# A change to a kernel

A Trainium2 kernel in Tile for eight cores. Each change is traced through the code before it is run; then its result is given, and at the end why.

## The inputs

From the reference program:

~~~python
D_MODEL = 2048
BATCH = 1
SEQ = 256
DEPTH = 1
GRID_W = 64
CTX_LEN = 256
MIX_WIDTH = D_MODEL
RWKV_WIDTH = D_MODEL // 2
RWKV_HEAD = 64
RWKV_HEADS = RWKV_WIDTH // RWKV_HEAD
W_LORA = 64
A_LORA = 64
G_LORA = 128
GMLP_WIDTH = MIX_WIDTH - RWKV_WIDTH
GMLP_GROUPS = 16
GMLP_GROUP = GMLP_WIDTH // GMLP_GROUPS
CHUNK = 128
D_FF = 5632
N_MOD = 9
RWKV_IN = 3 * RWKV_WIDTH + W_LORA + A_LORA + G_LORA
IN_WIDTH = RWKV_IN + 2 * GMLP_WIDTH
RWKV_SPLITS = (RWKV_WIDTH, 2 * RWKV_WIDTH, 3 * RWKV_WIDTH,
               3 * RWKV_WIDTH + W_LORA, 3 * RWKV_WIDTH + W_LORA + A_LORA)
ALPHA = (2.0 * DEPTH) ** 0.25
BETA = (8.0 * DEPTH) ** -0.25
LN_EPS = 1e-5
GN_EPS = 64e-5
kernel_name = "hymba_rwkv7_gmlp_macaron_deepnorm_dit"
_first_inputs = setup_float32
_narrow_inputs = setup_float32
~~~

The reference program's inputs, by name, type and shape, before any split over the cores:

~~~text
x: bfloat16 [1, 256, 2048]
c: bfloat16 [1, 2048]
ctx: bfloat16 [1, 256, 2048]
c_ctx: bfloat16 [2048]
w_ada: bfloat16 [1, 2048, 18432]
b_ada: bfloat16 [1, 18432]
ln_g: bfloat16 [1, 3, 2048]
ln_b: bfloat16 [1, 3, 2048]
ffn_a_wi: bfloat16 [1, 2048, 11264]
ffn_a_wo: bfloat16 [1, 5632, 2048]
ffn_b_wi: bfloat16 [1, 2048, 11264]
ffn_b_wo: bfloat16 [1, 5632, 2048]
w_in: bfloat16 [1, 2048, 5376]
mu_shift: bfloat16 [1, 3328]
w0: bfloat16 [1, 2, 1024]
w_up: bfloat16 [1, 2, 64, 1024]
a0: bfloat16 [1, 2, 1024]
a_up: bfloat16 [1, 2, 64, 1024]
g_up: bfloat16 [1, 128, 1024]
k_k: bfloat16 [1, 1024]
k_a: bfloat16 [1, 1024]
r_k: bfloat16 [1, 16, 64]
gn_g: bfloat16 [1, 1024]
gn_b: bfloat16 [1, 1024]
gm_ln_g: bfloat16 [1, 1024]
gm_ln_b: bfloat16 [1, 1024]
gm_ws: bfloat16 [1, 16, 128, 128]
gm_bs: bfloat16 [1, 16, 128]
w_out: bfloat16 [1, 2048, 2048]
~~~

## The kernel

This version passes the check below.

~~~python
import ml_dtypes
import numpy as np
import concourse.bass as bass
from concourse import mybir
OP = mybir.AluOpType
AF = mybir.ActivationFunctionType
BF = mybir.dt.bfloat16
F32 = mybir.dt.float32
RG = [list(range(8))]
ALPHA = 2.0 ** 0.25
LN_EPS = 1e-5
GN_EPS = 64e-5
LOGW = -0.5 * float(np.exp(-0.5))
GELU_C = 0.7978845608028654
D = 2048
FF = 704
T = 256
def input_shard_spec():
    return {}
def _consts():
    p = np.arange(128)
    ident = np.eye(128)
    block = (p[:, None] // 64 == p[None, :] // 64) * 1.0
    a = p % 64
    j = np.arange(64)
    pre = (a[:, None] < j[None, :]) * 1.0
    post = (a[:, None] > j[None, :]) * 1.0
    eq = (a[:, None] == j[None, :]) * 1.0
    masks = [np.concatenate([pre, post], 1), np.concatenate([pre + eq, post + eq], 1)]
    lv = []
    for s in range(6):
        same = (a[:, None] >> (s + 1)) == (j[None, :] >> (s + 1))
        up_p = ((a[:, None] >> s) & 1) == 1
        up_j = ((j[None, :] >> s) & 1) == 1
        lv.append((same & up_p & ~up_j, same & ~up_p & up_j))
    for low, upp in lv:
        masks.append(np.concatenate([low, upp], 1) * 1.0)
    masks.append(np.concatenate([lv[0][1], lv[0][0]], 1) * 1.0)
    cls = [(p % 4 == q) for q in range(4)] + [(p % 2 == 0), (p % 2 == 1)]
    cls = np.stack(cls, 1) * 1.0
    sel = np.zeros((128, 128))
    sel[0, :64] = 1
    sel[1, 64:] = 1
    arr = np.concatenate([ident, block, eq, cls, np.zeros((128, 2)), sel, ident - block / 64], 1)
    return arr.astype(ml_dtypes.bfloat16), np.concatenate(masks, 1).astype(ml_dtypes.bfloat16)
def kernel(tc, ins, outs):
    nc = tc.nc
    V, S, G, PE = nc.vector, nc.scalar, nc.gpsimd, nc.tensor
    psp = nc.sync.partition_id()
    pact = nc.scalar.partition_id()
    pdve = nc.vector.partition_id()
    SYNC = mybir.DependencyInfo(mybir.DependencyClass.Sync, mybir.DependencyReason.DATA)
    ET = mybir.EngineType
    with tc.sbuf_pool(name="sb", bufs=1) as pool, tc.psum_pool(name="ps", bufs=1) as pp, \
            tc.manual_schedule(engines={ET.PE, ET.DVE, ET.Activation}):
        def st(name, shape, dt=BF, tag=None, bufs=None):
            kw = {}
            if tag:
                kw["tag"] = tag
            if bufs:
                kw["bufs"] = bufs
            return pool.tile(shape, dt, name=name, **kw)
        cnt = [0]
        def ps(tag, bufs, shape=(128, 512), dt=F32):
            cnt[0] += 1
            return pp.tile(list(shape), dt, name=f"ps{cnt[0]}", tag=tag, bufs=bufs)
        def pf():
            return ps("ffn", 2)
        def pd():
            return ps("dn", 2)
        def p1(dt=F32, n=512):
            return ps("s1", 4, (128, n), dt)
        def mm(out, lhsT, rhs, start, stop):
            PE.matmul(out, lhsT, rhs, start=start, stop=stop, skip_group_check=True)
        def tt(eng, out, a, b, op):
            eng.tensor_tensor(out, a, b, op=op)
        def after(a, b):
            tc.add_manual_dep(a.ins, b.ins.name, SYNC, reason="order")
        def xchg(out, in_, stream=None, **kw):
            with tc.collective(replica_groups=RG, shared_outs=[out], sems=1, stream=stream) as cc:
                (recv,) = cc.sems
                inc = cc.remote_dma_broadcast_einops(out, in_, remote_sem=recv, **kw)
                cc.wait_inc(recv, inc, acquire=[out])
                return cc.last_trigger
        def xchg2(outs_, in_, compute, **kw):
            with tc.collective(replica_groups=RG, shared_outs=outs_, sems=2) as cc:
                incs = []
                for half in range(2):
                    yield from compute(half)
                    incs.append(cc.remote_dma_broadcast_einops(outs_[half], in_(half), remote_sem=cc.sems[half], **kw))
                for half in range(2):
                    cc.wait_inc(cc.sems[half], incs[half], acquire=[outs_[half]])
        def run(g, label=None):
            for x in g:
                if label is not None and x == label:
                    return
        def weave(main, filler, every=1, label=None):
            n = 0
            for x in main:
                if label is not None and x == label:
                    return
                n += 1
                if n % every == 0:
                    next(filler, None)
        recent = []
        depth = [2]
        def ld(out, in_):
            i = nc.sync.dma_start(out=out, in_=in_)
            if len(recent) >= depth[0]:
                after(i, recent[-depth[0]])
            recent.append(i)
            return i
        carr, marr = _consts()
        NCC = carr.shape[1]
        cdram = nc.inline_tensor(carr, name="kconsts")
        mdram = nc.inline_tensor(marr, name="kmasks")
        cst = st("cst", [128, NCC])
        S.dma_start(out=cst[:], in_=cdram[:, :])
        ident = cst[:, 0:128]
        block = cst[:, 128:256]
        i64 = cst[:, 256:320]
        cls = cst[:, 320:326]
        sel2 = cst[0:2, 328:456]
        center = cst[:, 456:584]
        cT = st("cT", [128, 2, 16])
        S.dma_start(out=cT[:, 0, :], in_=ins["c"][0].rearrange("(p k) -> p k", k=16))
        S.dma_start(out=cT[:, 1, :], in_=ins["c_ctx"].rearrange("(p k) -> p k", k=16))
        wada_v = ins["w_ada"][0].rearrange("(p k) n -> p k n", k=16)
        wada = {}
        def load_wada(j):
            ts_ = []
            for kh in range(2):
                if j < 5:
                    t = st(f"wada{j}{kh}", [128, 8, 256], tag="wada", bufs=4)
                else:
                    t = st(f"wada{j}{kh}", [128, 8, 256], tag=f"w{'gu'[j % 2]}{(j - 5) // 2}{kh}")
                ld(t[:], wada_v[:, kh * 8:kh * 8 + 8, bass.ds(psp * 256 + j * 2048, 256)])
                ts_.append(t)
            wada[j] = ts_
        xin = {}
        def load_x(s):
            xin[s] = st(f"in_{s}", [128, 2, D], tag="in", bufs=2)
            for b in range(2):
                ld(xin[s][:, b], ins[s][0][b * 128:b * 128 + 128, :])
        bada = st("bada", [18, 128])
        bview = ins["b_ada"][0].rearrange("(j n) -> j n", j=9)
        for i in range(2):
            S.dma_start(out=bada[i * 9:i * 9 + 9, :], in_=bview[:, bass.ds(pact * 256 + i * 128, 128)])
        load_wada(0)
        load_wada(1)
        load_x("x")
        def load_wi(nm, grps):
            wi = ins[f"ffn_{nm}_wi"][0].rearrange("(k p) n -> p k n", p=128)
            w = {}
            for grp in grps:
                for kh in range(2):
                    ks = slice(kh * 8, kh * 8 + 8)
                    if grp < 2:
                        for q, off in (("g", 0), ("u", 5632)):
                            w[q, grp, kh] = st(f"w{q}{nm}{grp}{kh}", [128, 8, 256], tag=f"w{q}{grp}{kh}")
                            ld(w[q, grp, kh][:], wi[:, ks, bass.ds(psp * FF + off + grp * 256, 256)])
                    else:
                        t = st(f"wt{nm}{kh}", [128, 8, 384], tag=f"wt{kh}")
                        ld(t[:, :, 0:192], wi[:, ks, bass.ds(psp * FF + 512, 192)])
                        ld(t[:, :, 192:256], wi[:, ks, bass.ds(psp * FF + 5632 + 640, 64)])
                        ld(t[:, :, 256:384], wi[:, ks, bass.ds(psp * FF + 5632 + 512, 128)])
                        w["t", kh] = t
            return w
        def load_wo(nm):
            wo = ins[f"ffn_{nm}_wo"][0]
            o = []
            for kt in range(6):
                t = st(f"wo{nm}{kt}", [128, D], tag=f"wo{kt}")
                n = 128 if kt < 5 else 64
                if n == 64:
                    G.memset(t[64:128, :], 0.0)
                ld(t[0:n, :], wo[bass.ds(psp * FF + kt * 128, n), :])
                o.append(t)
            return o
        wA = load_wi("a", (0,))
        winv = ins["w_in"][0].rearrange("(k p) n -> p k n", p=128)
        win = {}
        def load_win(nm):
            off = {"wag": 3072, "k": 1024, "v": 2048, "r": 0, "u": 3328, "v2": 4352}[nm]
            if nm == "wag":
                win[nm] = st("win_wag", [128, 16, 256], tag="in", bufs=2)
                for kh in range(2):
                    ks = slice(kh * 8, kh * 8 + 8)
                    ld(win[nm][:, ks], winv[:, ks, off:off + 256])
            elif nm in ("u", "v2"):
                if "uv" not in win:
                    win["uv"] = st("win_uv", [128, 16, 256], tag="in", bufs=2)
                o = 0 if nm == "u" else 128
                win[nm] = win["uv"][:, :, o:o + 128]
                for kh in range(2):
                    ks = slice(kh * 8, kh * 8 + 8)
                    ld(win[nm][:, ks], winv[:, ks, bass.ds(psp * 128 + off, 128)])
            else:
                win[nm] = st(f"win_{nm}", [128, 16, 128], tag="wada", bufs=4)
                for kh in range(2):
                    ks = slice(kh * 8, kh * 8 + 8)
                    ld(win[nm][:, ks], winv[:, ks, bass.ds(psp * 128 + off, 128)])
        smask = st("smask", [128, 4, 64])
        G.memset(smask[:], 1.0)
        G.memset(smask[:, :, 0:1], 0.0)
        onesb = st("onesb", [128, 128])
        G.memset(onesb[:], 1.0 / D)
        epsc = st("epsc", [128, 2], F32)
        G.memset(epsc[:, 0:1], LN_EPS / ALPHA ** 2)
        G.memset(epsc[:, 1:2], GN_EPS)
        epg = st("epg", [128, 1], F32)
        G.memset(epg[:], 4.0 * LN_EPS)
        bT_ps = ps("s1", 4, (128, 18), BF)
        PE.transpose(bT_ps[:], bada[:], ident[0:18, 0:18])
        bT = st("bT", [128, 18], F32)
        V.tensor_copy(bT[:], bT_ps[:])
        prT = st("prT", [128, 160], F32)
        hb = st("hb", [128, 4], F32)
        kac = st("kac", [128, 2], F32)
        def params():
            prT_ps = ps("s1", 4, (128, 160), BF)
            PE.transpose(prT_ps[:, 0:64], prm[:], ident[0:64, 0:64])
            PE.transpose(prT_ps[:, 64:160], lnp[:], ident[0:96, 0:96])
            V.tensor_copy(prT[:], prT_ps[:])
            V.tensor_scalar_mul(hb[:], prT[:, 35:39], 0.5)
            V.tensor_scalar_mul(kac[:, 0:1], col(40), 0.5)
            V.tensor_scalar(kac[:, 1:2], col(40), -0.5, 1.0, op0=OP.mult, op1=OP.add)
        def col(r):
            return prT[:, r:r + 1]
        def lng(l):
            return prT[:, 64 + l * 16:64 + l * 16 + 16]
        def lnb(l):
            return prT[:, 112 + l * 16:112 + l * 16 + 16]
        cth = st("cth", [128, 32], F32)
        S.activation(cth[:], cT[:].rearrange("p a k -> p (a k)"), AF.Tanh, scale=0.5)
        cs1 = st("cs1", [128, 32], F32)
        V.scalar_tensor_tensor(cs1[:], cth[:], 1.0, cT[:].rearrange("p a k -> p (a k)"), op0=OP.add, op1=OP.mult)
        csb = st("csb", [128, 2, 16])
        V.tensor_scalar_mul(csb[:].rearrange("p a k -> p (a k)"), cs1[:], 0.5)
        prm = st("prm", [64, 128])
        G.memset(prm[:], 0.0)
        def prow(r0, ap):
            S.dma_start(out=prm[r0:r0 + ap.shape[0], :], in_=ap)
        mu3 = ins["mu_shift"][0][0:3072].rearrange("(m n) -> m n", m=3)
        prow(30, mu3[:, bass.ds(pact * 128, 128)])
        prow(33, ins["mu_shift"][0][3072:3328].rearrange("(m n) -> m n", m=2))
        prow(35, ins["w0"][0][:, bass.ds(pact * 128, 128)])
        prow(37, ins["a0"][0][:, bass.ds(pact * 128, 128)])
        for r, nm in ((39, "k_k"), (40, "k_a"), (42, "gn_g"), (43, "gn_b"), (18, "gm_ln_g"), (19, "gm_ln_b")):
            prow(r, ins[nm][0:1, bass.ds(pact * 128, 128)])
        prow(41, ins["r_k"].rearrange("a h n -> a (h n)")[:, bass.ds(pact * 128, 128)])
        lnp = st("lnp", [96, 128])
        for n, nm in enumerate(("ln_g", "ln_b")):
            S.dma_start(out=lnp[n * 48:n * 48 + 48, :], in_=ins[nm][0].rearrange("l (k p) -> (l k) p", p=128))
        modF = st("modF", [128, 9, 2, 16], F32)
        def do_mods(js, behind=None, late=False):
            n = len(js)
            own = st(f"mo{js[0]}", [128, n, 2, 2], F32)
            for jj, j in enumerate(js):
                pm = p1()
                for i in range(2):
                    for k in range(16):
                        mm(pm[:, i * 2:i * 2 + 2], wada[j][k // 8][:, k % 8, i * 128:i * 128 + 128], csb[:, :, k], k == 0, k == 15)
                bj = bT[:].rearrange("p (i j) -> p i j", j=9)[:, :, j:j + 1]
                i_ = V.tensor_tensor(own[:, jj], pm[:, 0:4].rearrange("p (i s) -> p i s", s=2), bj.broadcast_to([128, 2, 2]), op=OP.add)
                if behind is not None:
                    after(i_, behind)
                if j % 3 == 1:
                    V.tensor_scalar_add(own[:, jj], own[:, jj], 1.0)
            al = st(f"ma{js[0]}", [128, 8, n, 2, 2], F32)
            xchg(al[:], own[:], stream="mods", repeat="R p j i s -> S p R j i s")
            if late:
                return lambda: spread(js, al)
            spread(js, al)
        def spread(js, al):
            for jj, j in enumerate(js):
                for i in range(2):
                    V.tensor_copy(modF[:, j].rearrange("p s (r i) -> p s r i", i=2)[:, :, :, i],
                                  al[:, :, jj, i, :].rearrange("p r s -> p s r"))
        xT = {}
        xres = {}
        def do_transposes(s):
            xT[s] = st(f"xT_{s}", [128, 16, T], tag=f"h_{s}")
            for k in range(0, 16, 2):
                pt = ps("s1", 4, (128, 2, T), BF)
                for kk in range(2):
                    for b in range(2):
                        PE.transpose(pt[:, kk, b * 128:b * 128 + 128], xin[s][:, b, (k + kk) * 128:(k + kk + 1) * 128], ident)
                if k % 4 == 0:
                    V.tensor_copy(xT[s][:, k:k + 2, :], pt[:])
                else:
                    S.copy(xT[s][:, k:k + 2, :], pt[:])
            xres[s] = st(f"xres_{s}", [128, 16, 32], tag=f"xres_{s}")
            V.tensor_copy(xres[s][:], xT[s][:, :, bass.ds(pdve * 32, 32)])
        def modulate0(s):
            si = 0 if s == "x" else 1
            for k in range(16):
                V.tensor_scalar(xT[s][:, k, :], xT[s][:, k, :], modF[:, 1, si, k:k + 1],
                                modF[:, 0, si, k:k + 1], op0=OP.mult, op1=OP.add)
            return lambda k: xT[s][:, k, :].rearrange("p (r t) -> p r t", t=32)
        def silu_mul(nm, f, pq, n):
            a = st(f"act_{nm}{f}", [128, T], tag=f"act{f}", bufs=2 if f < 2 else 1)
            th = st(f"th_{nm}{f}", [128, T], F32, tag="th", bufs=2)
            up = pq[:, 256:512] if n == 128 else pq[64:128, 0:256]
            if n < 128:
                G.memset(a[n:128, :], 0.0)
            S.activation(th[0:n], pq[0:n, 0:256], AF.Tanh, scale=0.5)
            V.scalar_tensor_tensor(th[0:n], th[0:n], 1.0, pq[0:n, 0:256], op0=OP.add, op1=OP.mult)
            tt(V, a[0:n], th[0:n], up, OP.mult)
            return a
        def r3(ap):
            return ap.rearrange("p (r t) -> p r t", t=32)
        def up_pair(w, h, nm, grp, acts):
            pqs = [pf(), pf()]
            for kh in range(2):
                for f in range(2):
                    for half, q in enumerate("gu"):
                        for k in range(8):
                            if k == 4:
                                yield
                            mm(r3(pqs[f][:, half * 256:half * 256 + 256]), w[q, grp, kh][:, k, f * 128:f * 128 + 128],
                               h(kh * 8 + k), kh == 0 and k == 0 and half == 0, kh == 1 and k == 7)
                        yield
                    if kh == 1:
                        acts.append(silu_mul(nm, grp * 2 + f, pqs[f], 128))
            yield "pair"
        def up_last(w, h, nm, acts):
            pq = pf()
            for half in range(2):
                for k in range(16):
                    mm(r3(pq[:, half * 256:half * 256 + 256]), w["t", k // 8][:, k % 8, half * 256:half * 256 + 128], h(k), k == 0, k == 15)
                    if k % 4 == 3:
                        yield
            acts.append(silu_mul(nm, 4, pq, 128))
            pq = pf()
            for k in range(16):
                mm(r3(pq[:, 0:256]), w["t", k // 8][:, k % 8, 128:256], h(k), k == 0, k == 15)
                if k % 4 == 3:
                    yield
            acts.append(silu_mul(nm, 5, pq, 64))
            yield
        def up(w, h, nm, acts):
            yield from up_pair(w, h, nm, 0, acts)
            yield from up_pair(w, h, nm, 1, acts)
            yield from up_last(w, h, nm, acts)
        def down(o, acts, gate, nm, hs, got):
            part = st(f"part_{nm}", [128, 2, 8, 8, 32], tag=f"h_{hs}")
            got += [st(f"got_{nm}{half}", [128, 8, 8, 32], tag=f"got{half}") for half in range(2)]
            def compute(half):
                for d2 in range(4):
                    pq = pd() if d2 % 2 else pf()
                    for q in range(2):
                        dt_ = half * 8 + d2 * 2 + q
                        n = len(acts)
                        for kt in range(n):
                            mm(pq[:, q * 256:q * 256 + 256], o[kt][:, dt_ * 128:dt_ * 128 + 128], acts[kt][:], kt == 0, kt == n - 1)
                    for q in range(2):
                        dt_ = half * 8 + d2 * 2 + q
                        dst = part[:, half, :, d2 * 2 + q, :]
                        src = r3(pq[:, q * 256:q * 256 + 256])
                        if q == 0:
                            S.activation(dst, src, AF.Copy, scale=gate[:, dt_:dt_ + 1])
                        else:
                            V.tensor_scalar_mul(dst, src, gate[:, dt_:dt_ + 1])
                    yield
            yield from xchg2([g[:] for g in got], lambda half: part[:, half], compute, rearrange="R p S d t -> S p R d t")
        last_gate = [None]
        def gates(m, si, f, nm):
            gt = st(f"gt_{nm}", [128, 16], F32)
            last_gate[0] = V.tensor_scalar_mul(gt[:], modF[:, 3 * m + 2, si, :], f / ALPHA)
            return gt
        def bt_(ap, n=16):
            return ap.unsqueeze(2).broadcast_to([128, n, 32])
        def bm_(ap, n=16):
            return ap.unsqueeze(1).broadcast_to([128, n, 32])
        def lnorm(got, res, nm, out):
            y = st(f"y_{nm}", [128, 16, 32], F32, tag="m_lw")
            yb = st(f"yb_{nm}", [128, 16, 2, 32], tag="m_ex")
            stp = p1()
            for half in range(2):
                hs = slice(half * 8, half * 8 + 8)
                pq = p1()
                for r in range(8):
                    mm(pq[:, 0:256], ident, got[half][:, r].rearrange("p d t -> p (d t)"), r == 0, r == 7)
                tt(V, y[:, hs], r3(pq[:, 0:256]), res[:, hs], OP.add)
                S.activation(yb[:, hs, 1, :], y[:, hs], AF.Square)
                V.tensor_copy(yb[:, hs, 0, :], y[:, hs])
                yield
            for k in range(16):
                mm(stp[:, 0:64], onesb[:], yb[:, k].rearrange("p a t -> p (a t)"), k == 0, k == 15)
            yield
            sm = st(f"sm_{nm}", [128, 4, 32], F32, tag="sm")
            V.tensor_copy(sm[:, 0], stp[:, 0:32])
            tt(V, sm[:, 2], sm[:, 0], sm[:, 0], OP.mult)
            tt(V, sm[:, 1], stp[:, 32:64], sm[:, 2], OP.subtract)
            S.activation(sm[:, 2], sm[:, 1], AF.Ln, bias=epsc[:, 0:1])
            S.activation(sm[:, 3], sm[:, 2], AF.Exp, scale=-0.5)
            for half in range(2):
                hs = slice(half * 8, half * 8 + 8)
                tt(V, y[:, hs], y[:, hs], bm_(sm[:, 0], 8), OP.subtract)
                if half == 1:
                    yield
            for half in range(2):
                hs = slice(half * 8, half * 8 + 8)
                tt(V, y[:, hs], y[:, hs], bm_(sm[:, 3], 8), OP.mult)
                out.append(y[:, hs])
                yield
        def affine_coef(l, si, nm, m):
            ab = st(f"ab_{nm}", [128, 2, 16], F32)
            tt(V, ab[:, 0], lng(l), modF[:, 3 * m + 1, si, :], OP.mult)
            tt(V, ab[:, 1], lnb(l), modF[:, 3 * m + 1, si, :], OP.mult)
            tt(V, ab[:, 1], ab[:, 1], modF[:, 3 * m, si, :], OP.add)
            return ab
        def ln_next(got, res, nm0, ab, hs_, nm, out):
            own = st(f"ho_{nm}", [128, 16, 32], tag="ho")
            tm = st(f"tm_{nm}", [128, 16, 32], F32, tag="m_cf")
            h = st(f"h_{nm}", [128, 2, 8, 8, 32], tag=f"h_{hs_}")
            zs = []
            ln = lnorm(got, res, nm0, zs)
            def compute(half):
                for _ in ln:
                    yield
                    if len(zs) > half:
                        break
                hs = slice(half * 8, half * 8 + 8)
                tt(V, tm[:, hs], zs[half], bt_(ab[:, 0, hs], 8), OP.mult)
                tt(V, own[:, hs], tm[:, hs], bt_(ab[:, 1, hs], 8), OP.add)
                yield
            yield from xchg2([h[:, 0], h[:, 1]], lambda half: own[:, half * 8:half * 8 + 8], compute, repeat="R p d t -> S p R d t")
            out["z"] = zs
            out["h"] = lambda k: h[:, k // 8, :, k % 8, :]
            yield
        def residual(z, l, nm):
            res = st(f"res_{nm}", [128, 16, 32], F32, tag="resx")
            for half in range(2):
                hs = slice(half * 8, half * 8 + 8)
                tt(G, res[:, hs], z[half], bt_(lng(l)[:, hs], 8), OP.mult)
            tt(G, res[:], res[:], bt_(lnb(l)), OP.add)
            return res
        diag = {}
        def make_diag(nm, row, kinds):
            t = st(f"dg_{nm}_{len(kinds)}", [128, 5, 128], tag=f"dg_{nm}")
            om = st(f"om_{nm}_{len(kinds)}", [128, len(kinds) + 1], F32)
            V.tensor_scalar(om[:, 0:1], col(row), -1.0, 1.0, op0=OP.mult, op1=OP.add)
            for n, q in enumerate(kinds):
                tt(V, om[:, n + 1:n + 2], col(row), cls[:, q:q + 1], OP.mult)
            for n in range(len(kinds) + 1):
                G.tensor_scalar(t[:, n, :], ident, om[:, n:n + 1], None, op0=OP.mult)
            return t
        rows = {"r": 30, "k": 31, "v": 32, "wa": 33, "g": 34}
        diags = {}
        def diags_x():
            for nm in ("wa", "k", "v", "r", "g"):
                diags[nm, "x"] = make_diag(nm, rows[nm], (0, 1, 2, 3))
        def diags_ctx():
            for nm in ("wa", "k", "v"):
                diags[nm, "ctx"] = make_diag(nm, rows[nm], (4, 5))
        do_mods((0, 1))
        do_transposes("x")
        params()
        diags_x()
        hx0 = modulate0("x")
        depth[0] = 3
        wA.update(load_wi("a", (1,)))
        load_x("ctx")
        wA.update(load_wi("a", (2,)))
        load_wada(2)
        woA = load_wo("a")
        load_wada(3)
        load_wada(4)
        ax, ac, gotx, gotc = [], [], [], []
        upx, upc = up(wA, hx0, "ax", ax), None
        run(upx, "pair")
        do_transposes("ctx")
        run(upx, "pair")
        hc0 = modulate0("ctx")
        run(upx)
        do_mods((2,))
        upc = up(wA, hc0, "ac", ac)
        run(upc, "pair")
        run(down(woA, ax, gates(0, 0, 0.25, "ax"), "ax", "x", gotx))
        do_mods((3, 4), last_gate[0])
        depth[0] = 2
        mks = st("mks", [128, 9, 2, 64])
        ld(mks[:].rearrange("p m d j -> p (m d j)"), mdram[:, :])
        def mask(i, n):
            return mks[:, i].unsqueeze(2).broadcast_to([128, 2, n, 64])
        wup = st("wup", [128, 2, 128])
        aup = st("aup", [128, 2, 128])
        gup = st("gup", [128, 128])
        G.memset(wup[:], 0.0)
        G.memset(aup[:], 0.0)
        ld(wup[0:64], ins["w_up"][0].rearrange("d l n -> l d n")[:, :, bass.ds(psp * 128, 128)])
        ld(aup[64:128], ins["a_up"][0].rearrange("d l n -> l d n")[:, :, bass.ds(psp * 128, 128)])
        ld(gup[:], ins["g_up"][0][:, bass.ds(psp * 128, 128)])
        for nm in ("wag", "k", "v", "r", "u", "v2"):
            load_win(nm)
        depth[0] = 1
        for j in (5, 6, 7, 8):
            load_wada(j)
        wsn = st("wsn", [128, 2, 128])
        ld(wsn[:], ins["gm_ws"][0].rearrange("g p q -> p g q")[:, bass.ds(psp * 2, 2), :])
        bs2 = st("bs2", [2, 128])
        ld(bs2[:], ins["gm_bs"][0][bass.ds(psp * 2, 2), :])
        ab1x = affine_coef(0, 0, "1x", 1)
        ab1c = affine_coef(0, 1, "1c", 1)
        for _ in range(10):
            next(upc)
        LX = {}
        weave(ln_next(gotx, xres["x"], "ax", ab1x, "x", "1x", LX), upc)
        run(upc)
        run(upc)
        h1x = LX["h"]
        def proj(h, nm):
            pq = pd()
            w = win["wag" if nm in ("wa", "g") else nm]
            off = 128 if nm == "g" else 0
            for k in range(16):
                mm(r3(pq[:, 0:256]), w[:, k, off:off + 128], h(k), k == 0, k == 15)
            return pq
        def pad_of(pq, nm, s):
            if s == "x":
                pad = st(f"pad_{nm}{s}", [128, 6, 66], tag="pad", bufs=3)
                G.memset(pad[:], 0.0)
                S.copy(pad[:, 1:5, 1:65], pq[:, 0:256].rearrange("p (r c) -> p r c", c=64))
                return [pad[:, 1:5, 1:65], pad[:, 1:5, 0:64], pad[:, 1:5, 2:66], pad[:, 0:4, 1:65], pad[:, 2:6, 1:65]]
            pad = st(f"pad_{nm}{s}", [128, 258], tag="pad", bufs=3)
            G.memset(pad[:], 0.0)
            S.copy(pad[:, 1:257], pq[:, 0:256])
            return [pad[:, 1:257], pad[:, 0:256], pad[:, 2:258]]
        def shift(views, nm, s):
            o = p1()
            dg = diags[nm, s]
            for n, v in enumerate(views):
                dst = o[:, 0:256].rearrange("p (r c) -> p r c", c=64) if s == "x" else o[:, 0:256]
                mm(dst, dg[:, n, :], v, n == 0, n == len(views) - 1)
            return o[:, 0:256]
        def bc2(ap):
            return ap.unsqueeze(1).broadcast_to([128, 2, T])
        def fl(t):
            return t.rearrange("p d t -> p (d t)")
        def prep(h, s, R):
            isx = s == "x"
            wk = lambda nm, shape, dt=F32: st(f"{nm}_{s}", shape, dt, tag=f"m_{nm}")
            keep = lambda nm, shape, dt=BF: st(f"{nm}_{s}", shape, dt, tag=f"k_{nm}_{s if nm in ('GT', 'H', 'eL') else ''}")
            pq = proj(h, "wa")
            va = pad_of(pq, "wa", s)
            yield
            pq = proj(h, "k")
            vk = pad_of(pq, "k", s)
            wa = shift(va, "wa", s)
            twa = wk("twa", [128, T], BF)
            S.activation(twa[0:64], wa[0:64], AF.Tanh)
            V.tensor_copy(twa[64:128], wa[64:128])
            yield
            pq = proj(h, "v")
            vv = pad_of(pq, "v", s)
            zw = p1()
            za = p1()
            for d in range(2):
                mm(zw[:, d * 256:d * 256 + 256], wup[:, d, :], twa[:], True, True)
                mm(za[:, d * 256:d * 256 + 256], aup[:, d, :], twa[:], True, True)
            k_ps = shift(vk, "k", s)
            kk = wk("kk", [128, T])
            V.tensor_scalar_mul(kk[:], k_ps, col(39))
            xk = wk("xk", [128, T], BF)
            S.copy(xk[:], k_ps)
            sq = wk("sq", [128, T], BF)
            S.activation(sq[:], kk[:], AF.Square)
            lw = wk("lw", [128, 2, T])
            ic = wk("ic", [128, 2, T])
            for d in range(2):
                S.activation(lw[:, d, :], zw[:, d * 256:d * 256 + 256], AF.Tanh, bias=hb[:, d:d + 1], scale=0.5)
            for d in range(2):
                S.activation(ic[:, d, :], za[:, d * 256:d * 256 + 256], AF.Tanh, bias=hb[:, 2 + d:3 + d], scale=0.5)
            yield
            ss = p1()
            mm(ss[:, 0:256], block, sq[:], True, True)
            nr = wk("nr", [128, T])
            V.tensor_scalar_max(nr[:], ss[:, 0:256], 1e-24)
            S.activation(nr[:], nr[:], AF.Ln)
            S.activation(nr[:], nr[:], AF.Exp, scale=-0.5)
            v_ps = shift(vv, "v", s)
            xv = keep("xv", [128, T])
            S.copy(xv[:], v_ps)
            V.tensor_scalar(fl(lw[:]), fl(lw[:]), 1.0, LOGW, op0=OP.add, op1=OP.mult)
            yield "A"
            cf = wk("cf", [128, 2, T])
            ex = wk("ex", [128, 2, T])
            sm1 = smask[:].rearrange("p a b -> p (a b)")
            eL = keep("eL", [128, 2, 4], F32)
            R["eL"] = eL
            en = wk("en", [128, 2, T], BF)
            exb = wk("exb", [128, 2, T], BF)
            V.tensor_tensor_scan(cf[:, 0, :], sm1, lw[:, 0, :], 0.0, OP.mult, OP.add)
            tt(V, ex[:, 0, :], cf[:, 0, :], lw[:, 0, :], OP.subtract)
            S.activation(en[:, 0, :], cf[:, 0, :], AF.Exp, scale=-1.0)
            S.activation(exb[:, 0, :], ex[:, 0, :], AF.Exp)
            V.tensor_tensor_scan(cf[:, 1, :], sm1, lw[:, 1, :], 0.0, OP.mult, OP.add)
            S.activation(eL[:], cf[:].rearrange("p d (c l) -> p d c l", l=64)[:, :, :, 63], AF.Exp)
            c1 = cf[:, 1, :].rearrange("p (c l) -> p c l", l=64)
            tt(V, ex[:, 1, :].rearrange("p (c l) -> p c l", l=64), c1[:, :, 63:64].broadcast_to([128, 4, 64]), c1, OP.subtract)
            tt(V, cf[:, 1, :], ex[:, 1, :], lw[:, 1, :], OP.add)
            S.activation(exb[:, 1, :], ex[:, 1, :], AF.Exp)
            S.activation(en[:, 1, :], cf[:, 1, :], AF.Exp, scale=-1.0)
            yield
            icn = wk("icn", [128, 2, T], BF)
            kdf = wk("kdf", [128, 2, T], BF)
            kkb = wk("kkb", [128, T], BF)
            tt(V, kkb[:], kk[:], nr[:], OP.mult)
            V.tensor_scalar(fl(icn[:]), fl(ic[:]), -0.5, -0.5, op0=OP.mult, op1=OP.add)
            tt(V, icn[:], bc2(kkb[:]), icn[:], OP.mult)
            Ap = keep("Ap", [128, 2, T])
            tt(V, Ap[:], bc2(kkb[:]), exb[:], OP.mult)
            Bn = keep("Bn", [128, 2, T])
            tt(V, fl(Bn[:]), fl(icn[:]), fl(en[:]), OP.mult)
            yield
            V.tensor_scalar(fl(kdf[:]), fl(ic[:]), kac[:, 0:1], kac[:, 1:2], op0=OP.mult, op1=OP.add)
            tt(V, kdf[:], kdf[:], bc2(xk[:]), OP.mult)
            Kt = keep("Kt", [128, 2, T])
            tt(V, fl(Kt[:]), fl(kdf[:]), fl(en[:]), OP.mult)
            yield "B"
            def transposed():
                pt = ps("s1", 4, (128, 4, 128), BF)
                for d in range(2):
                    for b in range(2):
                        PE.transpose(pt[:, d * 2 + b, :], Ap[:, d, b * 128:b * 128 + 128], ident)
                for hh in range(2):
                    S.copy(RHS[:, :, hh, :, 64:128], pt[:, :, hh * 64:hh * 64 + 64].rearrange("p (d b) k -> p d b k", d=2))
                yield
                pt = ps("s1", 4, (128, 8, 128), BF)
                for d in range(2):
                    for b in range(2):
                        PE.transpose(pt[:, d * 2 + b, :], Bn[:, d, b * 128:b * 128 + 128], ident)
                        PE.transpose(pt[:, 4 + d * 2 + b, :], Kt[:, d, b * 128:b * 128 + 128], ident)
                S.copy(Bt[:].rearrange("p d b k -> p (d b) k"), pt[:, 0:4, :])
                S.copy(Ktt[:].rearrange("p d b k -> p (d b) k"), pt[:, 4:8, :])
                yield
            RHS = keep("RHS", [128, 2, 2, 2, 128])
            Vt = keep("Vt", [128, 2, 128])
            Bt = keep("Bt", [128, 2, 2, 128])
            Ktt = keep("Ktt", [128, 2, 2, 128])
            if isx:
                pr = proj(h, "r")
                vr = pad_of(pr, "r", s)
                yield
                pg = proj(h, "g")
                vg = pad_of(pg, "g", s)
                r_ps = shift(vr, "r", s)
                xr = wk("xr", [128, T], BF)
                S.copy(xr[:], r_ps)
                ei = wk("ei", [128, 2, T], BF)
                S.activation(fl(ei[:]), fl(cf[:]), AF.Exp)
                yield
                g_ps = shift(vg, "g", s)
                sg = wk("sg", [128, T])
                S.activation(sg[:], g_ps, AF.Tanh, scale=0.5)
                sgb = wk("sgb", [128, T], BF)
                V.tensor_scalar(sgb[:], sg[:], 0.5, 0.5, op0=OP.mult, op1=OP.add)
                Rt = keep("Rt", [128, 2, T])
                tt(V, Rt[:], bc2(xr[:]), ei[:], OP.mult)
                yield
                gp = pd()
                mm(gp[:, 0:256], gup[:], sgb[:], True, True)
                R["g"] = keep("gg", [128, T])
                S.copy(R["g"][:], gp[:, 0:256])
                rb = st("rb", [128, T], F32, tag="m_sg")
                tt(G, rb[:], kdf[:, 0, :], kdf[:, 1, :], OP.add)
                rbb = wk("rbb", [128, T], BF)
                V.tensor_scalar_mul(xr[:], xr[:], col(41))
                tt(G, rbb[:], rb[:], xr[:], OP.mult)
                yield "C"
            else:
                yield "C"
            def bonus():
                bp = p1()
                mm(bp[:, 0:256], block, rbb[:], True, True)
                c2 = keep("c2", [128, T])
                tt(V, c2[:], bp[:, 0:256], xv[:], OP.mult)
                V.tensor_scalar_add(c2[:], c2[:], col(43))
                tt(V, c2[:], c2[:], R["g"][:], OP.mult)
                V.tensor_scalar_mul(R["g"][:], R["g"][:], col(42))
                R["c2"] = c2
            def prods(types):
                banks = []
                for hh in range(2):
                    bk = p1()
                    hs = slice(hh * 64, hh * 64 + 64)
                    for ti, (l, r) in enumerate(types):
                        for d in range(2):
                            for b in range(2):
                                c0 = ti * 256 + (d * 2 + b) * 64
                                for cp in range(2):
                                    t0 = b * 128 + cp * 64
                                    mm(bk[cp * 64:cp * 64 + 64, c0:c0 + 64], l[hs, d, t0:t0 + 64], r[hs, d, t0:t0 + 64], True, True)
                    banks.append(bk)
                return banks
            NT = wk("NT", [128, 2, 2, 2, 64], BF)
            LkT = wk("LkT", [128, 2, 2, 2, 64], BF)
            X = wk("X0", [128, 2, 2, 2, 64], BF)
            Q = wk("Q0", [128, 2, 2, 2, 64], BF)
            i64b = i64.unsqueeze(1).broadcast_to([128, 8, 64])
            v8 = lambda t: t.rearrange("p d h b j -> p (d h b) j")
            v1 = lambda t: t.rearrange("p d h b j -> p (d h b j)")
            q4 = lambda ap: ap.rearrange("p (d b j) -> p d b j", d=2, b=2)
            bk = prods([(Ap, Bn), (Bn, Ap)])
            for hh in range(2):
                tt(V, NT[:, :, hh], q4(bk[hh][:, 256:512]), mask(0, 2), OP.mult)
                tt(V, X[:, :, hh], q4(bk[hh][:, 0:256]), mask(2, 2), OP.mult)
            tt(V, v8(X[:]), v8(X[:]), i64b, OP.add)
            for hh in range(2):
                tt(V, Q[:, :, hh], q4(bk[hh][:, 256:512]), mask(8, 2), OP.mult)
            tt(V, v8(Q[:]), v8(Q[:]), i64b, OP.add)
            yield "D"
            def rest():
                bk = prods([(Kt, Ap), (Bn, Rt)] if isx else [(Kt, Ap)])
                for hh in range(2):
                    tt(V, LkT[:, :, hh], q4(bk[hh][:, 0:256]), mask(0, 2), OP.mult)
                    if isx:
                        tt(V, ArbT[:, :, hh], q4(bk[hh][:, 256:512]), mask(1, 2), OP.mult)
                yield
                yield from transposed()
                pt = ps("s1", 4, (128, 2, 128))
                for b in range(2):
                    mm(pt[:, b, :], xv[:, b * 128:b * 128 + 128], center, True, True)
                S.copy(Vt[:], pt[:])
                yield
                if isx:
                    bk = prods([(Kt, Rt)])
                    for hh in range(2):
                        tt(V, ArkT[:, :, hh], q4(bk[hh][:, 0:256]), mask(1, 2), OP.mult)
                    yield
                lv_ps = p1()
                each(lv_ps, u8(LkT), lambda u: Vt[:, u % 2, hsl(u)])
                S.copy(RHS[:].rearrange("p d h b k -> p (d h b) k")[:, :, 0:64], lv_ps[:].rearrange("p (u k) -> p u k", k=64))
                yield
                if isx:
                    bonus()
                    yield
            if isx:
                ArbT = keep("ArbT", [128, 2, 2, 2, 64])
                ArkT = keep("ArkT", [128, 2, 2, 2, 64])
            cps = [(cp, slice(cp * 64, cp * 64 + 64)) for cp in range(2)]
            def each(out_ps, l, r, w=64, start=True):
                for u in range(8):
                    for cp, c in cps:
                        mm(out_ps[c, u * w:u * w + w], l(u)[c], r(u)[c], start, True)
            u8 = lambda t: (lambda u: t[:, u // 4, (u // 2) % 2, u % 2, :])
            hsl = lambda u: slice(((u // 2) % 2) * 64, ((u // 2) % 2) * 64 + 64)
            more = rest()
            QT = wk("QT", [128, 2, 2, 2, 64], BF)
            f1 = lambda t: t.rearrange("p h b j -> p (h b j)")
            f2 = lambda t: t.rearrange("p h b j -> p (h b) j")
            Xd = [X[:, d] for d in range(2)]
            Qd = [Q[:, d] for d in range(2)]
            def quad(out_ps, off, l, r, start):
                for u in range(4):
                    for cp, c in cps:
                        mm(out_ps[c, off + u * 64:off + u * 64 + 64], l[c, u // 2, u % 2, :], r[c, u // 2, u % 2, :], start, True)
            for s_ in range(1, 6):
                m1s = []
                for d in range(2):
                    m1p = p1()
                    quad(m1p, 0, NT[:, d], Xd[d], True)
                    M1 = st(f"M1_{s}{s_}{d}", [128, 2, 2, 64], tag=f"M1{d}")
                    tt(V, f2(M1[:]), m1p[:, 0:256].rearrange("p (u j) -> p u j", j=64),
                       mks[:, 2 + s_, d:d + 1, :].broadcast_to([128, 4, 64]), OP.mult)
                    m1s.append(M1)
                next(more, None)
                yield
                for d in range(2):
                    M1 = m1s[d][:]
                    xq = p1()
                    for cp, c in cps:
                        mm(xq[c, 0:256], i64[c], f1(Qd[d][c]), True, False)
                    quad(xq, 0, M1, Qd[d], False)
                    if s_ < 5:
                        Qn = st(f"Q{s_}_{s}{d}", [128, 2, 2, 64], tag=f"Q{d}", bufs=2)[:]
                        quad(xq, 256, Qd[d], M1, True)
                        Xn = st(f"X{s_}_{s}{d}", [128, 2, 2, 64], tag=f"X{d}", bufs=2)[:]
                        tt(V, f1(Xn), xq[:, 256:512], f1(Xd[d]), OP.add)
                        Xd[d] = Xn
                    else:
                        Qn = QT[:, d]
                    S.copy(f1(Qn), xq[:, 0:256])
                    Qd[d] = Qn
                yield
            run(more)
            Q = QT
            yield "E"
            RH = RHS[:].rearrange("p d h b k -> p (d h b) k")
            WZ = keep("WZ", [128, 8, 128])
            for half in range(2):
                wp = p1()
                for u4 in range(4):
                    u = half * 4 + u4
                    for cp, c in cps:
                        mm(wp[c, u4 * 128:u4 * 128 + 128], u8(Q)(u)[c], RH[c, u, :], True, True)
                (V.tensor_copy if half else S.copy)(WZ[:, half * 4:half * 4 + 4, :].rearrange("p u k -> p (u k)"), wp[:])
            yield
            GT = keep("GT", [128, 2, 4, 64])
            H = keep("H", [128, 2, 2, 2, 64])
            for cp, c in cps:
                gp_ = p1()
                for u in range(8):
                    d, b = u // 4, u % 2
                    db, hs = d * 2 + b, hsl(u)
                    mm(gp_[hs, db * 64:db * 64 + 64], WZ[c, u, 64:128], Bt[c, d, b, hs], True, True)
                    mm(gp_[hs, 256 + db * 64:256 + db * 64 + 64], Bt[c, d, b, hs], WZ[c, u, 0:64], True, False)
                    mm(gp_[hs, 256 + db * 64:256 + db * 64 + 64], Ktt[c, d, b, hs], Vt[c, b, hs], False, True)
                tt(V, GT[:, cp], gp_[:, 0:256].rearrange("p (u k) -> p u k", k=64), i64.unsqueeze(1).broadcast_to([128, 4, 64]), OP.add)
                ev = eL[:].rearrange("p d (b c) -> p d b c", c=2)[:, :, :, cp:cp + 1]
                for d in range(2):
                    tt(V, H[:, cp, d], gp_[:, 256 + d * 128:256 + d * 128 + 128].rearrange("p (u k) -> p u k", k=64),
                       ev[:, d].broadcast_to([128, 2, 64]), OP.mult)
            R["GT"], R["H"] = GT, H
            yield "F"
            if isx:
                PT = Rt[:].rearrange("p d (b c t) -> p d b c t", c=2, t=64)
                YB = keep("YB", [128, 2, 2, 64], F32)
                for cp, c in cps:
                    bk_ = p1()
                    for u in range(8):
                        db, hs = (u // 4) * 2 + u % 2, hsl(u)
                        mm(bk_[hs, db * 64:db * 64 + 64], WZ[c, u, 64:128], u8(ArbT)(u)[c], True, True)
                    for hh in range(2):
                        hs = slice(hh * 64, hh * 64 + 64)
                        for b in range(2):
                            o = bk_[hs, 256 + b * 64:256 + b * 64 + 64]
                            for d in range(2):
                                u = d * 4 + hh * 2 + b
                                mm(o, WZ[c, u, 0:64], u8(ArbT)(u)[c], d == 0, False)
                                mm(o, Vt[c, b, hs], u8(ArkT)(u)[c], False, d == 1)
                    for d in range(2):
                        tt(V, PT[:, d, :, cp, :], bk_[:, d * 128:d * 128 + 128].rearrange("p (b t) -> p b t", t=64),
                           Rt[:, d, :].rearrange("p (b c t) -> p b c t", c=2, t=64)[:, :, cp, :], OP.add)
                    V.tensor_copy(YB[:, :, cp, :], bk_[:, 256:384].rearrange("p (b t) -> p b t", t=64))
                R["PT"], R["YB"] = PT, YB
            yield
        def gelu2(nm, src):
            x = st(f"gx_{nm}", [128, T], F32, tag="m_kk")
            S.copy(x[:], src)
            q = st(f"gq_{nm}", [128, T], F32, tag="m_nr")
            S.activation(q[:], src, AF.Square)
            V.tensor_scalar(q[:], q[:], 0.044715, 1.0, op0=OP.mult, op1=OP.add)
            tt(V, q[:], q[:], x[:], OP.mult)
            S.activation(q[:], q[:], AF.Tanh, scale=GELU_C)
            o = st(f"go_{nm}", [128, T])
            V.scalar_tensor_tensor(o[:], q[:], 1.0, x[:], op0=OP.add, op1=OP.mult)
            return o
        gel = {}
        def gm_proj():
            pqs = []
            for nm in ("v2", "u"):
                pq = pd()
                for k in range(16):
                    mm(r3(pq[:, 0:256]), win[nm][:, k, :], h1x(k), k == 0, k == 15)
                    if k % 4 == 3:
                        yield
                pqs.append((nm, pq))
            for nm, pq in pqs:
                gel[nm] = gelu2(nm, pq[:, 0:256])
                yield
        mix1 = st("mix1", [128, T])
        def gm_mix():
            gcp = p1()
            mm(gcp[:, 0:256], center, gel["v2"][:], True, True)
            yield
            gsq = st("gsq", [128, T], tag="m_sq")
            S.activation(gsq[:], gcp[:, 0:256], AF.Square)
            yield
            gvp = p1()
            mm(gvp[:, 0:256], block, gsq[:], True, True)
            grs = st("grs", [128, T], F32, tag="m_nr")
            S.activation(grs[:], gvp[:, 0:256], AF.Ln, bias=epg[:], scale=1.0 / 64)
            S.activation(grs[:], grs[:], AF.Exp, scale=-0.5)
            gz = st("gz", [128, T], F32, tag="m_kk")
            tt(V, gz[:], gcp[:, 0:256], grs[:], OP.mult)
            gzb = st("gzb", [128, T], tag="go_v2")
            V.tensor_scalar(gzb[:], gz[:], col(18), col(19), op0=OP.mult, op1=OP.add)
            yield
            pt = ps("s1", 4, (128, 4, 128), BF)
            for g_ in range(2):
                PE.transpose(pt[:, g_, :], wsn[:, g_, :], ident)
                PE.transpose(pt[:, 2 + g_, :], gzb[:, g_ * 128:g_ * 128 + 128], ident)
            wsT = st("wsT", [128, 4, 128], tag="xres_x")
            V.tensor_copy(wsT[:], pt[:])
            yield
            mxp = p1()
            mm(mxp[:, 0:256].rearrange("p (b q) -> p b q", b=2), sel2, bs2[:].unsqueeze(1).broadcast_to([2, 2, 128]), True, False)
            for b in range(2):
                for g_ in range(2):
                    gs = slice(g_ * 64, g_ * 64 + 64)
                    mm(mxp[gs, b * 128:b * 128 + 128], wsT[:, 2 + b, gs], wsT[:, g_, :], False, True)
            V.scalar_tensor_tensor(mix1[:], mxp[:, 0:256], 0.5, gel["u"][:], op0=OP.mult, op1=OP.mult)
        Rx, Rc, LC = {}, {}, {}
        px = prep(h1x, "x", Rx)
        run(px, "A")
        diags_ctx()
        weave(down(woA, ac, gates(0, 1, 0.25, "ac"), "ac", "ctx", gotc), px)
        run(px, "C")
        gp = gm_proj()
        weave(ln_next(gotc, xres["ctx"], "ac", ab1c, "ctx", "1c", LC), gp)
        run(gp)
        run(px, "D")
        m5 = do_mods((5,), late=True)
        m6 = do_mods((6, 7, 8), late=True)
        wout = {}
        for n in range(2):
            wout[n] = st(f"wout{n}", [128, D], tag="wada", bufs=4)
            ld(wout[n][:], ins["w_out"][0][bass.ds(psp * 128 + n * 1024, 128), :])
        depth[0] = 2
        wB = load_wi("b", (0, 1, 2))
        woB = load_wo("b")
        pc = prep(LC["h"], "ctx", Rc)
        weave(pc, px, 1, "A")
        gm = gm_mix()
        weave(px, gm)
        run(pc, "C")
        run(gm)
        run(pc, "D")
        m5()
        m6()
        x1 = residual(LX["z"], 0, "1x")
        run(pc)
        M = {}
        def step(d, chunk, R, nm):
            b, cp = chunk // 2, chunk % 2
            new = st(f"M_{nm}{d}{chunk}", [128, 64])
            if M.get(d) is None:
                V.tensor_copy(new[:], R["H"][:, cp, d, b, :])
            else:
                sp_ = p1()
                for hh in range(2):
                    hs = slice(hh * 64, hh * 64 + 64)
                    mm(sp_[hs, 0:64], R["GT"][hs, cp, d * 2 + b, :], M[d][hs, :], True, True)
                V.scalar_tensor_tensor(new[:], sp_[:, 0:64], R["eL"][:, d, chunk:chunk + 1], R["H"][:, cp, d, b, :],
                                       op0=OP.mult, op1=OP.add)
            M[d] = new
        for i in range(4):
            for d in range(2):
                step(d, i if d == 0 else 3 - i, Rc, "c")
        M0 = {}
        for i in range(4):
            for d in range(2):
                ch = i if d == 0 else 3 - i
                M0[d, ch] = M[d]
                if i < 3:
                    step(d, ch, Rx, "x")
        yp = p1()
        for ch in range(4):
            b, cp = ch // 2, ch % 2
            for hh in range(2):
                hs = slice(hh * 64, hh * 64 + 64)
                for d in range(2):
                    mm(yp[hs, ch * 64:ch * 64 + 64], M0[d, ch][hs, :], Rx["PT"][hs, d, b, cp, :], d == 0, d == 1)
        yy = st("yy", [128, T], F32, tag="m_kk")
        tt(V, yy[:], yp[:, 0:256], Rx["YB"][:].rearrange("p b c t -> p (b c t)"), OP.add)
        yyb = st("yyb", [128, T], tag="m_sq")
        S.activation(yyb[:], yy[:], AF.Square)
        gs_ = p1()
        mm(gs_[:, 0:256], block, yyb[:], True, True)
        gr = st("gr", [128, T], F32, tag="m_nr")
        S.activation(gr[:], gs_[:, 0:256], AF.Ln, bias=epsc[:, 1:2], scale=1.0 / 64)
        S.activation(gr[:], gr[:], AF.Exp, scale=-0.5)
        tt(V, yy[:], yy[:], Rx["g"][:], OP.mult)
        tt(V, yy[:], yy[:], gr[:], OP.mult)
        mix0 = st("mix0", [128, T])
        tt(V, mix0[:], yy[:], Rx["c2"][:], OP.add)
        goto, L2 = [], {}
        ab2 = affine_coef(1, 0, "2x", 2)
        run(down([wout[1], wout[0]], [mix1, mix0], gates(1, 0, 1.0, "wo"), "wo", "x", goto))
        run(ln_next(goto, x1, "wo", ab2, "x", "2x", L2))
        h2 = L2["h"]
        ab, gotb, z3 = [], [], []
        run(up(wB, h2, "bx", ab))
        x2 = residual(L2["z"], 1, "2x")
        run(down(woB, ab, gates(2, 0, 0.25, "bx"), "bx", "x", gotb))
        run(lnorm(gotb, x2, "bx", z3))
        ob = st("ob", [128, 16, 32], tag="ho")
        tm = st("tm3", [128, 16, 32], F32, tag="m_cf")
        for half in range(2):
            hs = slice(half * 8, half * 8 + 8)
            tt(V, tm[:, hs], z3[half], bt_(lng(2)[:, hs], 8), OP.mult)
            tt(V, ob[:, hs], tm[:, hs], bt_(lnb(2)[:, hs], 8), OP.add)
        pt = ps("s1", 4, (128, 4, 128), BF)
        for q in range(4):
            for i in range(4):
                PE.transpose(pt[q * 32:q * 32 + 32, i, :], ob[:, q * 4 + i, :], ident)
        fin = st("fin", [128, 512], tag="k_Ap_")
        V.tensor_copy(fin[:], pt[:].rearrange("p i c -> p (i c)"))
        fall = st("fall", [128, 8, 512], tag="in", bufs=2)
        xchg(fall[:], fin[:], repeat="R p c -> S p R c")
        ov = outs[0][0].rearrange("(r t) (q c) -> q t r c", t=32, c=512)
        for q in range(4):
            (nc.sync if q % 2 == 0 else nc.scalar).dma_start(out=ov[q], in_=fall[q * 32:q * 32 + 32])
~~~

## The check

Each version is built for the chip and then run in the instruction-level simulator with its race detector on. The run must end, and the outputs must be finite and agree with the reference within bounds. A version can fail by a data race, a semaphore race, a deadlock, NaN or inf, wrong values, a read of memory that it has not written, or a refusal by the build. The simulator fills memory that was never written with NaN and refuses most reads of bytes that still belong to an earlier tile. Tile gives a tile its slot at its first write; tiles of one tag take their slots in the order in which the code first writes them, while other ready work may be reordered; a deadlock over slots is found when the kernel is built.

## Change 1, to the kernel above

~~~diff
--- before.py
+++ after.py
@@ -94,6 +94,11 @@
             for x in g:
                 if label is not None and x == label:
                     return
+        def until(g, label):
+            for x in g:
+                if x == label:
+                    return
+                yield
         def weave(main, filler, every=1, label=None):
             n = 0
             for x in main:
@@ -457,9 +462,9 @@
                 diags[nm, "ctx"] = make_diag(nm, rows[nm], (4, 5))
         do_mods((0, 1))
         do_transposes("x")
+        hx0 = modulate0("x")
         params()
         diags_x()
-        hx0 = modulate0("x")
         depth[0] = 3
         wA.update(load_wi("a", (1,)))
         load_x("ctx")
@@ -581,7 +586,7 @@
             S.activation(nr[:], nr[:], AF.Ln)
             S.activation(nr[:], nr[:], AF.Exp, scale=-0.5)
             v_ps = shift(vv, "v", s)
-            xv = keep("xv", [128, T])
+            xv = st(f"xv_{s}", [128, T], tag="k_xv", bufs=2)
             S.copy(xv[:], v_ps)
             V.tensor_scalar(fl(lw[:]), fl(lw[:]), 1.0, LOGW, op0=OP.add, op1=OP.mult)
             yield "A"
@@ -655,7 +660,7 @@
                 g_ps = shift(vg, "g", s)
                 sg = wk("sg", [128, T])
                 S.activation(sg[:], g_ps, AF.Tanh, scale=0.5)
-                sgb = wk("sgb", [128, T], BF)
+                sgb = st("sgb", [128, T], tag="m_twa")
                 V.tensor_scalar(sgb[:], sg[:], 0.5, 0.5, op0=OP.mult, op1=OP.add)
                 Rt = keep("Rt", [128, 2, T])
                 tt(V, Rt[:], bc2(xr[:]), ei[:], OP.mult)
@@ -897,7 +902,9 @@
         px = prep(h1x, "x", Rx)
         run(px, "A")
         diags_ctx()
-        weave(down(woA, ac, gates(0, 1, 0.25, "ac"), "ac", "ctx", gotc), px)
+        xb = until(px, "B")
+        weave(down(woA, ac, gates(0, 1, 0.25, "ac"), "ac", "ctx", gotc), xb)
+        run(xb)
         run(px, "C")
         gp = gm_proj()
         weave(ln_next(gotc, xres["ctx"], "ac", ab1c, "ctx", "1c", LC), gp)
@@ -912,12 +919,13 @@
         depth[0] = 2
         wB = load_wi("b", (0, 1, 2))
         woB = load_wo("b")
+        weave(gm_mix(), px)
         pc = prep(LC["h"], "ctx", Rc)
-        weave(pc, px, 1, "A")
-        gm = gm_mix()
-        weave(px, gm)
+        ca = until(pc, "A")
+        weave(ca, px, 1)
+        run(ca)
+        run(px)
         run(pc, "C")
-        run(gm)
         run(pc, "D")
         m5()
         m6()
~~~

### Trace

1. Hunks, in the diff's order.
- `until(g, label)`: a new generator wrapper, Python only.
- `modulate0("x")` moves ahead of `params()` and `diags_x()`. It touches `xT["x"]`, `modF` and DVE order.
- `xv` goes from `keep` (tag `k_xv_`, one slot) to tag `k_xv`, `bufs=2`, still bf16 [128, 256].
- `sgb` goes from tag `m_sgb` to `m_twa`, same shape and dtype.
- `down(... "ac")` is now woven with `xb = until(px, "B")`, followed by `run(xb)`.
- `gm_mix()` moves before `pc` and is woven with `px`. Then `ca = until(pc, "A")` is woven with `px`, and `run(px)` follows. `weave(px, gm)` and `run(gm)` go. This touches tags `s1`, `dn`, `m_*`, `k_*`.

2. What does `px` do in the old code? `compute` yields 4 times per half, so `down` gives 8 filler calls. After "A", `px` yields twice, then "B", then three times, then "C", then "D". The 8 calls consume "C" and "D", so the old `run(px, "C")` meets no further "C" and exhausts `px`. The old later weaves had nothing left to interleave, so the new interleavings are really new and need checking.

3. New control flow. In the down weave, `xb` yields twice and stops at "B"; later `next(filler, None)` calls return None. `return` inside `until` leaves `px` alive, since the name still refers to it. `run(xb)` finds it ended. `run(px, "C")` then really stops at "C", and `run(px, "D")` really stops at "D". What remains of `px` is five levels of two yields, "E", one yield, "F" and the tail.

4. Early `modulate0`. It reads `modF` (written by `spread` in `do_mods((0, 1))`) and `xT`. It reads no `prT`. `xres` is copied inside `do_transposes`, still before the in-place update. `params` still precedes `diags_x` and every later `col`/`lng`. The `prT_ps` tile in `s1` is read at once. Closed.

5. `sgb` on `m_twa`. First writes in order: `twa_x`, `sgb`, `twa_ctx`. `twa_x` is last read by `mm(zw...)`/`mm(za...)` before "A". `sgb` is last read by `mm(gp[:, 0:256], gup[:], sgb[:], True, True)` before "C". `twa_ctx` is written in the second step of `pc`, later than both. `st` defaults to BF, so the dtype is unchanged. Closed.

6. Space: `k_xv` adds 512 bytes per partition and `m_sgb` removes 512. Net zero.

7. `down` woven with `px` from "A" to "B": these steps use no PSUM; they write `cf`, `ex`, `eL`, `en`, `exb`, `icn`, `kdf`, `kkb`, `Ap`, `Bn` and `Kt`. `down` uses tags `ffn`, `dn`, `h_ctx`, `got0`, `got1`. No shared slot. Closed.

8. `ln_next` for ctx now runs with `px` parked at "C". It takes `m_lw` (`y_ac`), `m_ex` (`yb_ac`) and `m_cf` (`tm_1c`). Can `px` still need `lw_x`, `ex_x` or `cf_x`? The last read of `lw` is `tt(V, cf[:, 1, :], ex[:, 1, :], lw[:, 1, :], OP.add)`; of `ex`, that line or the `exb` Exp; of `cf`, `S.activation(fl(ei[:]), fl(cf[:]), AF.Exp)`, before "C". All are behind. The gelu tiles take `m_kk` and `m_nr`, whose x tiles end at `kkb`, before "B". The woven `gm_proj` holds two `dn` tiles; `ln_next` uses only `s1`. Closed.

9. Does `LX["z"]` in `m_lw` (read by `residual` much later in the code) block `lw_x`? Those reads are on GpSimd, outside the manually ordered engines, and need only `prT` and the free `resx` slot, so they can go early. No line of the change alters that. Closed.

10. `weave(gm_mix(), px)`: four gm yields, so four `px` steps. Count `s1` tiles with readers still to come (limit 4).
- After gm yield 1, `gcp` is live until `gz`. `px` level 1 writes an `m1p` and reads it, twice, then `prods` fills two banks: `gcp` + 2 = 3.
- After yield 2, `gcp` plus one `xq` at a time: 2. Then gm writes `gvp`: 2, and `gz` ends `gcp`.
- After yield 3, level 2: `m1p` tiles, then one `pt` in `transposed`. After yield 4, `xq` again.
- gm's `pt` and `mxp` are each read within their own step.
Never above 3. Closed.

11. SBUF in that weave. gm takes `m_sq`, `m_nr`, `m_kk`, `go_v2` and `xres_x`. `px` past "D" touches `NT`, `LkT`, `M1*`, `X*`, `Q*`, `RHS`, `Bt`, `Ktt` and so on, none of them. `gzb` on `go_v2` follows that tile's only read, the `gcp` matmul. `xres_x` was read by the x `ln_next`. gm's inputs exist: `gel` after `run(gp)`, `wsn` and `bs2` loaded earlier.

12. `weave(ca, px)`. `pc` has three yields before "A", hence three `px` steps: level 3 M1 with `transposed`'s second part; level 3 Q; level 4 M1 with the `Vt` part. `pc` peaks in its third step with `zw`, `za` and `k_ps`: 3 in `s1`, all read in that step. No `px` `s1` tile crosses a yield. `proj` takes `dn`, which `px` no longer uses. Closed.

13. Which slots does `pc` take while `px` is unfinished? `pad` (all x pads were read by "C"), `twa`, `kk`, `xk`, `sq`, `lw`, `ic`, `nr` and `xv`. `m_kk`, `m_sq` and `m_nr` were last held by `gz`, `gsq` and `grs`, all finished because gm ended first. `m_xk` and `m_ic` end with `kdf`; `m_lw` with `y_ac`, whose `z` has no later reader.

14. `xv` is the sharp one. `S.copy(xv[:], v_ps)` for ctx is issued in `pc`'s fourth step, while `bonus` for x has yet to run `tt(V, c2[:], bp[:, 0:256], xv[:], OP.mult)`. With one slot the ordered ACT stream would wait for a reader behind it. With `bufs=2` the ctx tile takes the second slot. Closed.

15. `run(px)` ends `px` before `pc` passes "A", so the single-slot `k_Ap_`, `k_Bn_`, `k_RHS_`, `k_WZ_`, `m_NT` and the like are all free when ctx writes them. `GT`, `H` and `eL` have per-stream tags. At level 5 `next(more)` does `ArkT`; `run(more)` does `lv_ps` and `bonus`, all before "E" reads `RHS`.

16. Loads: `wout0` and `wout1` on `wada` (4 slots) meet `win_k`, `win_v` and `win_r`; `win_r` is freed by the r projection before "C", so both fit. Collective order (`down ac`, ctx `ln_next`, mods 5, mods 6–8) is unchanged, as `px` holds none.

17. Weighing: in the new interleavings no slot is requested before its holder's last reader on the manually ordered engines, PSUM stays within four `s1` banks, and no operand is computed differently. The riskiest access is the early `xv_ctx` write, closed by `tag="k_xv", bufs=2`. A pass is forecast.

Verdict before the run: it passes the check (chance of passing: 91 in 100).

### Result

The version passed the check.

## Why change 1 passed

A near version deadlocked:

~~~text
concourse.bass_interp.DeadlockException: Deadlock detected!
Tile grs_2393 (needed by I-2394, InstActivation from kernel.py::880) is waiting for a slot of tag 'm_nr' of pool 'sb' (bufs=1); all of that tag's slots are held by nr_ctx_2251.
Tile ps109_2422 (needed by I-2423, InstMatmult from kernel.py::74) is waiting for a slot of tag 's1' of pool 'ps' (bufs=4); all of that tag's slots are held by ps100_2308, ps106_2391, ps107_2400, ps108_2411.
If the tiles on a line above must be live at the same time, raise bufs= for their tag or give some of them another tag.
[cut]
~~~

From that version to this one:

~~~diff
--- before.py
+++ after.py
@@ -920,13 +920,11 @@
         wB = load_wi("b", (0, 1, 2))
         woB = load_wo("b")
+        weave(gm_mix(), px)
         pc = prep(LC["h"], "ctx", Rc)
         ca = until(pc, "A")
         weave(ca, px, 1)
         run(ca)
-        gm = gm_mix()
-        weave(until(px, "E"), gm)
+        run(px)
         run(pc, "C")
-        run(gm)
-        run(px)
         run(pc, "D")
         m5()
~~~

The easiest place to break is the shared one-slot scratch of `gm_mix` and `prep`: tags `m_nr`, `m_kk`, `m_sq`. In this version `weave(gm_mix(), px)` stands before `pc = prep(LC["h"], "ctx", Rc)`, and `weave` exhausts its main generator. So `gsq`, `grs` and `gz` are written and read before ctx `prep` asks for those slots.

The near version created `gm` after `run(ca)` and wove it with `px`, while `pc` stood at "A". By then `nr_ctx` was written and held `m_nr`. Its last reader is `tt(V, kkb[:], kk[:], nr[:], OP.mult)`, after "A", and issued only by the later `run(pc, "C")`. The message says so: `grs_2393` waits for `m_nr`, held by `nr_ctx_2251`. The kernel runs PE, DVE and Activation under `manual_schedule`, in the order of the code. The reader that would free the slot is on DVE, and ahead of it there stands `tt(V, gz[:], gcp[:, 0:256], grs[:], OP.mult)`, which needs `grs`. So the Ln into `grs` waits for a reader that stands behind a reader of `grs`. The `s1` line, with all four banks held, likely follows from that stall.

The other risk, `xv_ctx` written before `bonus` reads `xv_x`, is met by `tag="k_xv", bufs=2`; no run without it is shown.

On a chip. No chip run of this version is shown, and a pass in the simulator leaves that open.

The trace in hindsight. The forecast was right. Step 13 decided it: "all finished because gm ended first" is exactly what the near version broke. Step 14 covers the second risk.
Step 10's "Never above 3" holds for what it counts, tiles whose readers are still to come in the code: the peak is `gcp` with the two `prods` banks of `px`'s first step. It is not a count of slots held: readers still queued may keep all 4 held for a time. A new tile then waits only for readers ahead of it in program order, so the step stands.
The pass settles steps 10 to 15 for the checker.

To carry over. When woven generators share one-slot tags under a manual order, check at each parking yield which tiles still have readers behind it, and whether the other generator writes those tags before those readers are issued.
